# A change to a kernel

A Trainium2 kernel in raw Bass. Each change is traced through the code before it is run; then its result is given, and at the end why.

## The inputs

From the reference program:

~~~python
D_MODEL = 1024
BATCH = 1
SEQ = 512
DEPTH = 2
DEC_BATCH = 1
DEC_SEQ = 32
PAST_LEN = 256
CHUNK = 64
HEAD_DIM = 64
H_A = 8
H_B = 4
H_C = 16
D_A = H_A * HEAD_DIM
D_B = H_B * 2 * HEAD_DIM
D_C = H_C * HEAD_DIM
IN_AB = 3 * D_A + 3 * D_B
IN_C = 3 * D_C + H_C
A_LEFT_CHUNKS = 8
A_PAST = A_LEFT_CHUNKS * CHUNK
A_BAND = A_PAST + CHUNK
REL_CLIP = 128
D_FF = 2816
N_SUB = 3
MACARON_W = 0.5
Q_BLOCK = 128
EPS = 1e-6
NEG_INF = -1e30
FORGET_BIAS_INIT = 3.0
ATTN_SCALE = HEAD_DIM ** -0.5
kernel_name = 'hybrid_chunk_stream_encoder_step'
_drawn_inputs = setup_inputs
def setup_inputs(seed: int = 0) -> dict:
    key = jax.random.key(seed)
    ks = jax.random.split(key, 32)
    n_even = (DEPTH + 1) // 2
    n_odd = DEPTH // 2
    a_win = min(A_PAST, PAST_LEN)
    def nrm(k, shape, s):
        return jax.random.normal(k, shape, jnp.float32) * s
    return {
        'x_prompt': nrm(ks[0], (BATCH, SEQ, D_MODEL), 1.0),
        'x_sample': nrm(ks[1], (DEC_BATCH, DEC_SEQ, D_MODEL), 1.0),
        'c_prompt': nrm(ks[2], (BATCH, D_MODEL), 1.0),
        'c_sample': nrm(ks[3], (DEC_BATCH, D_MODEL), 1.0),
        'cache_a_k': nrm(ks[4], (n_even, DEC_BATCH, a_win, H_A, HEAD_DIM), 1.0),
        'cache_a_v': nrm(ks[5], (n_even, DEC_BATCH, a_win, H_A, HEAD_DIM), 1.0),
        'cache_b_k': nrm(ks[6], (n_even, DEC_BATCH, PAST_LEN, H_B, 2 * HEAD_DIM), 1.0),
        'cache_b_v': nrm(ks[7], (n_even, DEC_BATCH, PAST_LEN, H_B, 2 * HEAD_DIM), 1.0),
        'cache_c_k': nrm(ks[8], (n_odd, DEC_BATCH, PAST_LEN, H_C, HEAD_DIM), 1.0),
        'cache_c_v': nrm(ks[9], (n_odd, DEC_BATCH, PAST_LEN, H_C, HEAD_DIM), 1.0),
        'cache_c_logf': jax.nn.log_sigmoid(FORGET_BIAS_INIT + nrm(ks[10], (n_odd, DEC_BATCH, PAST_LEN, H_C), 1.0)),
        'w_ada': nrm(ks[11], (DEPTH, D_MODEL, 3 * N_SUB * D_MODEL), 0.1 * D_MODEL ** -0.5),
        'b_ada': nrm(ks[12], (DEPTH, 3 * N_SUB * D_MODEL), 0.02),
        'norm_pre': 1.0 + nrm(ks[13], (DEPTH, N_SUB, D_MODEL), 0.05),
        'norm_post': 1.0 + nrm(ks[14], (DEPTH, N_SUB, D_MODEL), 0.05),
        'ffn_w_gate': nrm(ks[15], (DEPTH, 2, D_MODEL, D_FF), D_MODEL ** -0.5),
        'ffn_w_up': nrm(ks[16], (DEPTH, 2, D_MODEL, D_FF), D_MODEL ** -0.5),
        'ffn_w_down': nrm(ks[17], (DEPTH, 2, D_FF, D_MODEL), D_FF ** -0.5),
        'w_in_ab': nrm(ks[18], (n_even, D_MODEL, IN_AB), D_MODEL ** -0.5),
        'w_out_ab': nrm(ks[19], (n_even, D_A + D_B, D_MODEL), (D_A + D_B) ** -0.5),
        'relpos_a': nrm(ks[20], (n_even, H_A, 2 * REL_CLIP + 1), 0.2),
        'lambda_b': nrm(ks[21], (n_even, 4, HEAD_DIM), 0.1),
        'subln_b': 1.0 + nrm(ks[22], (n_even, 2 * HEAD_DIM), 0.05),
        'w_in_c': nrm(ks[23], (n_odd, D_MODEL, IN_C), D_MODEL ** -0.5),
        'b_f': FORGET_BIAS_INIT + nrm(ks[24], (n_odd, H_C), 0.5),
        'w_out_c': nrm(ks[25], (n_odd, D_C, D_MODEL), D_C ** -0.5),
    }
def setup_inputs(seed=0):
    import zlib
    import numpy as np
    out = dict(_drawn_inputs(seed))
    spreads = {}
    factors = {'relpos_a': 2.927}
    for name, (base, spread) in spreads.items():
        noise = np.random.default_rng([zlib.crc32(name.encode()), seed]).standard_normal(out[name].shape)
        drawn = base * np.exp(spread * noise) if base else spread * noise
        out[name] = __import__('jax').numpy.asarray(drawn.astype(out[name].dtype))
    for name, factor in factors.items():
        out[name] = (out[name] * factor).astype(out[name].dtype)
    return out
~~~

## The kernel

This version passes the check below. Parts that the changes do not touch are left out, as marked.

~~~python
from contextlib import ExitStack
import numpy as np
import concourse.bass as bass
from concourse import mybir
F32 = mybir.dt.float32
F32R = mybir.dt.float32r
I32 = mybir.dt.int32
ALU = mybir.AluOpType
ACT = mybir.ActivationFunctionType
AX = mybir.AxisListType
P = 128
DM = 1024
KT = DM // P
# ... lines 14 to 19 stand in the diff
HD = 64
REL = 128
NSUB = 6
# ... lines 23 to 25 left out
PSLOTS = 4
NRAW, NREG = 4, 3
KIND = ["ffn", "ab", "ffn", "ffn", "c", "ffn"]
JOB = 512
JOB_U = 4
JB = JOB // P
START = (0, 2, 1, 3)
# ... lines 33 to 35 left out
DCH = ((0, 8), (8, 7), (15, 7))
ONCE = {"ffn": 6, "ab": 2, "c": 2}
POOL_X = {"ffn": (4, 5, 6, 7), "ab": (6, 7), "c": (6, 7)}
# ... lines 39 to 41 left out
GU_JOBS = {0: {f: 4 + i for i, f in enumerate((4, 6, 8, 10, 12, 14, 16, 18))},
# ... lines 43 to 47 left out
JOB_ORDER = list(START) + list(range(4, NJOB))
JOB_POS = {n: i for i, n in enumerate(JOB_ORDER)}
# ... lines 50 to 71 left out
    def load(self, name, tiles, split=True, hl=None):
# ... lines 73 to 90 left out
    def step(self, name, halves):
        self.done += 1
        for a in halves:
            self.count[name, a] = self.done
# ... lines 95 to 102 left out
        both = [(("d", j, m, c), (0, 1)) for m in range(6) for c in range(3)] + [(("d", j, 6, 0), (0, 1))]
        late = [("d", j, 6, 1), ("d", j, 6, 2), ("d", j, 7, 0), ("d", j, 7, 1), ("d", j, 7, 2)]
    else:
        both = [(("o", j, m), (0, 1)) for m in range(2)]
        late = [("o", j, m) for m in range(2, KT)]
    return both, [(u, (0,)) for u in late], [(u, (1,)) for u in late]
# ... lines 109 to 117 left out
    for j, kind in enumerate(KIND):
# ... lines 119 to 158 left out
def program(nc, ins, outs):
# ... lines 160 to 164 left out
    U = ws.units
# ... lines 166 to 177 left out
    rel_scratch = nc.dram_tensor("rel_scratch", (8, P, 384), F32, kind="Internal").ap()
# ... lines 179 to 193 left out
    with ExitStack() as ctx:
        def sem(name):
            return ctx.enter_context(nc.semaphore(name))
        cursor = [((nc.sbuf_base + 63) // 64) * 64]
        def sb_at(name, shape, dt, offset):
            return nc.alloc_sbuf_tensor_at(name, shape, dt, offset=offset)
        def size(shape):
            return int(np.prod(shape[1:])) * 4
        def sb(name, shape, dt=F32):
            t = sb_at(name, shape, dt, cursor[0])
            cursor[0] += (size(shape) + 31) // 32 * 32
            return t
# ... lines 206 to 213 left out
        y = sb_at("y", [P, KT, TOK], F32, h_at)
        pre = sb_at("pre", [P, KT, TOK], F32, lo_at)
        work = sb("work", [P, 2, TOK])
# ... lines 217 to 226 stand in the diff
        causal = sb("causal", [P, P])
        eps = sb("eps", [P, 1])
# ... lines 229 to 231 left out
        norms = sb("norms", [P, 2, NSUB, KT])
        ada_b = sb("ada_b", [P, 2, 9 * KT])
# ... lines 234 to 240 stand in the diff
        row_inv = sb("row_inv", [P, 10])
# ... lines 242 to 252 left out
        def slots(kind, n, at, cols=P):
# ... lines 254 to 311 left out
        lin = ctx.enter_context(nc.psum_tensor("lin", [P, 4, 512], F32))
        ps_s = ctx.enter_context(nc.psum_tensor("ps_s", [P, 2, 512], F32))
        ps_t = ctx.enter_context(nc.psum_tensor("ps_t", [P, 512], F32))
        ps_o = ctx.enter_context(nc.psum_tensor("ps_o", [P, 512], F32))
# ... lines 316 to 319 left out
        def half(a):
            return slice(a * HALF, (a + 1) * HALF)
        def groups(a):
# ... lines 323 to 338 stand in the diff
        start_in = [sem(f"start_in{k}") for k in range(JOB_U * len(START))]
# ... lines 340 to 354 left out
        x_copied = sem("x_copied")
# ... lines 356 to 362 left out
        sq_done = sem("sq_done")
        sq_added = sem("sq_added")
        xy_done = sem("xy_done")
# ... lines 366 to 371 stand in the diff
        y_norm = sem("y_norm")
        x_done_p = sem("x_done_p")
        x_done_v = sem("x_done_v")
        pre_done = sem("pre_done")
# ... lines 376 to 380 left out
        job_coef = sem("job_coef")
# ... lines 382 to 465 left out
        def stages(emit, kind, after_first=None):
# ... lines 467 to 505 left out
        def rstd_at(j, a, n):
            return 2 + 4 * j + 2 * a + n if j + 1 < NSUB else 2 + 4 * j + a + n
# ... lines 508 to 616 left out
        def _(pool):
# ... lines 618 to 639 left out
            def cross(j, m, a):
                n = last_before(j, m, a)
                xs, ys, total = x[:, m, half(a)], y[:, m, half(a)], sums[:, a, 2, :]
                pool.wait_ge(y_done, n + 1)
                if m == 0:
                    nc.gpsimd.tensor_tensor(total, xs, ys, ALU.mult).then_inc(xy_added, 1)
                    return
                pool.wait_ge(xy_added, n - 1)
                nc.gpsimd.tensor_tensor(xy[:, half(n % 2)], xs, ys, ALU.mult).then_inc(xy_done, 1)
                xy_n[0] += 1
                pool.wait_ge(xy_done, xy_n[0])
                pool.wait_ge(xy_added, n)
# ... lines 652 to 661 stand in the diff
                    pool.wait_ge(y_norm, 2 * KT * j + KT * a + m + 1)
                    nc.gpsimd.tensor_tensor(x[:, m, half(a)], x[:, m, half(a)], y[:, m, half(a)], ALU.add)\
                        .then_inc(x_done_p, 1)
            def ffn_end(j):
                last = j + 1 == NSUB
# ... lines 667 to 680 left out
            def mixer_end(j, kind):
                for m in range(2):
                    cross(j, m, 0)
                    cross(j, m, 1)
# ... lines 685 to 699 stand in the diff
            def kv(st):
                if st.st < 8:
                    n = who(st.kind, st.st)
                    pool.wait_ge(pv_done, st.at("pv"))
# ... lines 704 to 741 left out
        def _(pe):
# ... lines 743 to 746 left out
            def chunk(name, halves, out, hi, lo, k0=0, first=True, last=True, gradual=None, mid=None):
# ... lines 748 to 750 left out
                w_h, w_l = slot_hi[u["hl"]], slot_lo[u["hl"]]
# ... lines 752 to 759 stand in the diff
                                                 start=first and k == 0 and n == 0,
                                                 stop=last and k == u["tiles"] - 1 and n == 2)
                m.then_inc(unit_done, 1)
# ... lines 763 to 770 stand in the diff
# ... lines 771 to 780 left out
            def first_cols(i):
                pe.wait_ge(rows_out, i + 1)
                out = job_cols(START[i])
                for b in range(JB):
# ... lines 785 to 810 stand in the diff
                pe.wait_ge(y_done, end)
            def head(j, kind):
                names = head_order(kind, j)
                prev = j - 1
                for a in (0, 1):
# ... lines 816 to 824 stand in the diff
                            base = ITEMS * ffn_index(j)
                            b = item_banks(item)[int(up)][0]
                            if item >= 2:
# ... lines 828 to 833 stand in the diff
                            k = name[3] if name[0] == "q" else None
                            b = 1 if k is None else (0, 2, 3)[k]
# ... lines 836 to 843 left out
            def gate_up(j):
                base = ITEMS * ffn_index(j)
                sums_at = {f + 2: n for f, n in GU_JOBS[j].items()}
                for i in range(2 * HEAD, ITEMS):
                    f = items_gu[i][0]
                    for up, name in enumerate((("g", j, f), ("u", j, f))):
# ... lines 850 to 856 stand in the diff
                groups_of = out_order(kind, j)
                for part, group in enumerate(groups_of):
                    for i, (name, halves) in enumerate(group):
                        m = name[2]
                        c = name[3] if kind == "ffn" else 0
                        for a in halves:
                            if c == 0:
                                if m >= 2:
                                    pe.wait_ge(sq_done, last_before(j, m - 2, a) + 1)
                                    pe.wait_ge(y_done, last_before(j, m - 2, a) + 1)
                                elif kind == "ffn":
                                    pe.wait_ge(prod_done if m else gate_read, base + ITEMS)
                        if kind == "ffn" and m == 0:
# ... lines 870 to 879 stand in the diff
            pe.wait_ge(const_in, 16 * 6)
            nc.tensor.transpose(ps_s[:, 0, 0:16], c_rows[:], ident[0:16, 0:16])
            nc.tensor.transpose(ps_s[:, 0, 16:112], norm_rows[:], ident[0:96, 0:96]).then_inc(const_tr, 1)
            nc.tensor.transpose(ps_s[:, 1, 0:72], ada_rows[:, 0, :], ident[0:72, 0:72])
            nc.tensor.transpose(ps_s[:, 1, 72:144], ada_rows[:, 1, :], ident[0:72, 0:72]).then_inc(const_tr, 1)
            pe.wait_ge(x_in, 32)
            for m in range(KT):
                if m >= 2:
                    pe.wait_ge(x_copied, m - 1)
                for t in range(QT):
                    nc.tensor.transpose(lin[:, 2 * (m % 2), t * P:(t + 1) * P], x_nat[:, t, m * P:(m + 1) * P], ident[:])
                nc.tensor.transpose(lin[:, 2 * (m % 2) + 1, 0:DEC], x_nat[0:DEC, QT, m * P:(m + 1) * P],
                                    ident[0:DEC, 0:DEC]).then_inc(xt_ps, 1)
# ... lines 893 to 895 left out
# ... lines 896 to 906 stand in the diff
            first_cols(3)
            def stage(st):
# ... lines 909 to 912 left out
                def lin_chunk(s, part_half):
                    k, part = divmod(s, 4)
# ... lines 915 to 925 left out
                    if kt == KT - 1:
                        m.then_inc(unit_done, 1)
                        steps[0] += 1
                        assert ws.count[u["name"], 0] == steps[0], u["name"]
# ... lines 930 to 936 stand in the diff
                    elif step == 9:
                        pe.wait_ge(kv_evac, evs + 2)
                        src = vT[:, :]
# ... lines 940 to 953 left out
                def scores(j):
                    t, hh = order[j]
                    par, r = st.par, rows(order[j][0])
                    hs = slice(HD * hh, HD * hh + HD)
                    q0 = t * P if t < QT else SEQ
# ... lines 959 to 964 stand in the diff
# ... lines 965 to 1055 left out
            for j, kind in enumerate(KIND):
# ... lines 1057 to 1059 left out
                else:
# ... lines 1061 to 1073 left out
                    if kind == "ab":
                        for hd in range(4):
# ... lines 1076 to 1082 left out
                            nc.tensor.transpose(ps_s[:, 1, 0:DEC], b_nat[0:DEC, hd, QT, :],
                                                ident[0:DEC, 0:DEC]).then_inc(ot_ps, 1)
                    pe.wait_ge(o_lo_done, off["c"]["ot"] if kind == "ab" else off["c"]["ot"] + 40)
# ... lines 1086 to 1091 stand in the diff
                    pe.wait_ge(x_done_p, by_pool)
# ... lines 1093 to 1102 left out
        def _(act):
            def split(name):
                u = U[name]
                act.wait_ge(raw_in[u["slot"]], u["landed"])
                if u["hl_prev"] is not None:
                    act.wait_ge(unit_done, ws.after(u["hl_prev"]))
                dst = slot_hi[u["hl"]]
                nc.scalar.activation(dst[:, 0:u["tiles"], :], raw[:, u["slot"], 0:u["tiles"], 0:dst.shape[-1]], ACT.Copy)\
                    .then_inc(hi_done, 1)
            def half_split(u, part):
# ... lines 1113 to 1117 left out
                nc.scalar.activation(slot_hi[u["hl"]][:, t, :], raw[:, u["slot"], t, :], ACT.Copy)\
                    .then_inc(hi_done if part else hi_half, 1)
            def take(j, m, a):
                n = last_before(j, m, a)
# ... lines 1122 to 1152 stand in the diff
                    act.wait_ge(job_coef, JOB_POS[6 * j + m // JB] + 1)
                    for g, c in groups(a):
                        k = nc.scalar.activation(h_hi[:, m, c], pre[:, m, c], ACT.Identity,
                                                 bias=co_shift[:, j % 2, m, g:g + 1], scale=1.0)
                    k.then_inc(h_hi_done, 1)
            def gate(j, i):
# ... lines 1159 to 1163 left out
                elif j > 0:
                    act.wait_ge(sq_added, out_total(j - 1))
# ... lines 1166 to 1174 left out
            def load_table(n, func):
                nc.scalar.activation(warm[:, n:n + 1], eps[:, 0:1], func)
            def tail_ffn(j):
                nxt = None if j + 1 == NSUB else head_order(KIND[j + 1], j + 1)
# ... lines 1179 to 1216 stand in the diff
                    hidden(0, 0, range(4, KT))
# ... lines 1218 to 1224 stand in the diff
                act.wait_ge(job_summed, len(START))
# ... lines 1226 to 1289 left out
            for m in range(KT):
                act.wait_ge(x_copied, m + 1)
                if m >= 3:
                    act.wait_ge(x_summed, m - 2)
                nc.scalar.activation(sums[:, :, 0, :] if m == 0 else two(work[:, m % 2, :]), two(x[:, m, :]),
                                     ACT.Square).then_inc(x_squared, 1)
            def rows_of(i):
                act.wait_ge(rows_ps, i + 1)
                nc.scalar.activation(start_rows(i), start_bank(i)[:, :], ACT.Copy).then_inc(rows_out, 1)
            act.wait_ge(lam_done, 2)
            nc.scalar.activation(lam[:, 2:4], lam[:, 0:2], ACT.Exp).then_inc(lam_done, 1)
            rows_of(0)
# ... lines 1302 to 1308 stand in the diff
            rows_of(3)
            def first_stage(st, evac, empty_turn):
                j = st.j
                if st.kind == "c":
# ... lines 1313 to 1319 stand in the diff
                for k in range(3):
# ... lines 1321 to 1438 left out
        def _(dve):
            def split(name):
                u = U[name]
                dve.wait_ge(hi_done, u["idx"] + 1)
                w_h, w_l = slot_hi[u["hl"]], slot_lo[u["hl"]]
                nc.vector.tensor_tensor(w_l[:, 0:u["tiles"], :], raw[:, u["slot"], 0:u["tiles"], 0:w_l.shape[-1]],
                                        w_h[:, 0:u["tiles"], :].bitcast(F32), ALU.subtract).then_inc(lo_done, 1)
# ... lines 1446 to 1458 left out
            def step(ins):
                ins.then_inc(coef, 1)
                coef_n[0] += 1
                dve.wait_ge(coef, coef_n[0])
# ... lines 1463 to 1484 left out
            def coefs(n):
# ... lines 1486 to 1488 left out
                def spread(a):
                    return a.rearrange("p (k o) -> p k o", o=1).broadcast_to([P, JB, 2])
                bias = spread(ada_b[:, j // 3, f0:f0 + JB])
                dve.wait_ge(job_summed, JOB_POS[n] + 1)
                src = job_cols(n).rearrange("p (k g) -> p k g", g=2)
                if kind == 0:
                    nc.vector.tensor_tensor(co_shift[:, par, tiles, :], src, bias, ALU.add).then_inc(job_coef, 1)
# ... lines 1496 to 1498 left out
                if kind == 1:
                    nc.vector.scalar_tensor_tensor(co_scale[:, par, tiles, :], co_tmp[:], 1.0, gain, ALU.add, ALU.mult)\
                        .then_inc(job_coef, 1)
                    return
# ... lines 1503 to 1547 stand in the diff
            def inputs(j, a, tiles):
                for m in tiles:
                    if m < KT:
                        xs = x[:, m, half(a)]
                        if j > 0:
                            by_pool, by_dve = x_adds(j - 1, a, m)
                            if m in POOL_X[KIND[j - 1]]:
                                dve.wait_ge(x_done_p, by_pool)
                            else:
                                dve.wait_ge(y_norm, 2 * KT * (j - 1) + KT * a + m + 1)
# ... lines 1558 to 1571 stand in the diff
                        p = m - 1
                        dve.wait_ge(h_hi_done, 2 * KT * j + KT * a + m)
                        for g, c in groups(a):
                            k = nc.vector.scalar_tensor_tensor(h_lo[:, p, c], pre[:, p, c], co_shift[:, j % 2, p, g:g + 1],
                                                               h_hi[:, p, c].bitcast(F32), ALU.add, ALU.subtract)
                        k.then_inc(h_lo_done, 1)
            def product(j, i):
# ... lines 1579 to 1582 left out
                nc.vector.tensor_tensor(hidden_work(i), hidden_work(i), gate_out(i, True), ALU.mult).then_inc(prod_done, 1)
# ... lines 1584 to 1591 left out
            def tail_ffn(j):
                nxt = None if j + 1 == NSUB else head_order(KIND[j + 1], j + 1)
# ... lines 1594 to 1596 left out
                if nxt is None:
# ... lines 1598 to 1601 left out
                    invert(rstd_at(j, 1, 1), 1, 0)
                    new_x(j, 1, range(KT))
# ... lines 1604 to 1619 stand in the diff
                        dve.wait_ge(y_norm, 2 * KT * j + KT * a + m + 1)
                        nc.vector.tensor_tensor(x[:, m, half(a)], x[:, m, half(a)], y[:, m, half(a)], ALU.add)\
                            .then_inc(x_done_v, 1)
            def tail_mixer(j):
# ... lines 1624 to 1651 stand in the diff
                product(j, 0)
# ... lines 1653 to 1718 left out
            for m in range(KT + 1):
                if m < KT:
                    dve.wait_ge(xt_ps, m + 1)
                    nc.vector.tensor_copy(x[:, m, 0:SEQ], lin[:, 2 * (m % 2), :])
                    nc.vector.tensor_copy(x[:, m, SEQ:TOK], lin[:, 2 * (m % 2) + 1, 0:DEC]).then_inc(x_copied, 1)
# ... lines 1724 to 1730 left out
            lam_p = xy[:, 0:2 * HD].rearrange("p (a d) -> p a d", a=2)
            nc.vector.tensor_tensor(lam_p, lam_in[:, 0:4:2, :], lam_in[:, 1:4:2, :], ALU.mult).then_inc(lam_done, 1)
            dve.wait_ge(lam_done, 1)
# ... lines 1734 to 1740 stand in the diff
            step(nc.vector.tensor_scalar(sub_g[:], sub_g[:], 1.0 - LAM_INIT, None, ALU.mult))
# ... lines 1742 to 1756 left out
            def first_stage(st):
                j = st.j
                if st.kind == "c":
# ... lines 1760 to 1766 stand in the diff
                    step(nc.vector.memset(rel_bias[0:HD, :, 2 * P - HD:2 * P], NEG))
                    step(nc.vector.tensor_copy(dist[:], dist_i[:]))
# ... lines 1769 to 1773 left out
            def stage(st):
                order, att = st.order, st.att
                lag = 3 if att == "b" else 2
                def add_bias(j):
                    t, hh = order[j]
                    r, n = rows(t), keys(t)
                    dst = probs[0:r, j % PSLOTS, :]
# ... lines 1781 to 1814 left out
                def invert(j):
                    r = rows(order[j][0])
                    dve.wait_ge(exp_done, st.at("s") + j + 1)
                    nc.vector.reciprocal(row_inv[0:r, j:j + 1], row_sum[0:r, j:j + 1]).then_inc(inv_done, 1)
# ... lines 1819 to 1828 left out
                def take(j, q):
                    t, hh = order[j]
                    r = rows(t)
                    dve.wait_ge(pv_done, st.at("pv") + q + 1)
                    if att == "b":
                        nc.vector.tensor_copy(b_nat[0:r, st.tile_of(-1), t, :], ps_o[0:r, (q % 2) * P:(q % 2) * P + P])\
                            .then_inc(o_read, 1)
                        return
                    nq = q // 2
                    if nq >= 2:
                        dve.wait_ge(ot_ps, st.at("ot") + nq - 1)
                    dve.wait_ge(inv_done, st.at("s") + j + 1)
                    nc.vector.tensor_scalar(o_nat[0:r, nq % 2, HD * hh:HD * hh + HD],
                                            ps_o[0:r, (q % 2) * P:(q % 2) * P + HD], row_inv[0:r, j:j + 1],
                                            None, ALU.mult).then_inc(o_read, 1)
# ... lines 1844 to 1871 left out
            def forget_gate():
# ... lines 1873 to 1878 left out
                def logits(a):
                    dve.wait_ge(fl_in, 32)
# ... lines 1881 to 1887 stand in the diff
                dve.wait_ge(fl_act, 1)
                fl(nc.vector.tensor_scalar(u_t[:], e_t[:], 1.0, None, ALU.add))
# ... lines 1890 to 1951 left out
def kernel(**inputs):
# ... lines 1953 to 1956 left out
    for name in _INS:
        a = np.ascontiguousarray(inputs[name])
        arrays[f"in_{name}"] = a
        ins.append(nc.dram_tensor(f"in_{name}", a.shape, mybir.dt.from_np(a.dtype), kind="ExternalInput").ap())
# ... lines 1961 to 1964 left out
~~~

## The check

Each version is built for the chip and then run in the instruction-level simulator with its race detector on. The run must end, and the outputs must be finite and agree with the reference within bounds. A version can fail by a data race, a semaphore race, a deadlock, NaN or inf, wrong values, a read of memory that it has not written, or a refusal by the build. The simulator fills memory that was never written with NaN and refuses most reads of bytes that still belong to an earlier tile.

## Change 1, to the kernel above

~~~diff
--- before.py
+++ after.py
@@ -14,6 +14,8 @@
 SEQ, DEC, PAST = 512, 32, 256
 TOK = SEQ + DEC
 HALF = TOK // 2
+NG = 4
+GT = HALF // NG
 QT = SEQ // P
 D_FF = 2816
 FT = D_FF // P
@@ -217,10 +219,13 @@
         sums_at = cursor[0]
         sums = sb("sums", [P, 2, 3, HALF])
         xy = sb("xy", [P, TOK])
-        mean_x = sb("mean_x", [P, TOK])
+        mean_c = sb("mean_c", [P, 2, GT])
         acc_at = cursor[0]
-        rstd = sb("rstd", [P, 2, 2, HALF])
-        acc = sb_at("acc", [P, 2, JOB], F32, acc_at)
+        acc = sb("acc", [P, 2, JOB])
+        rstd = sb_at("rstd", [P, 2, HALF], F32, acc_at)
+        root = sb_at("root", [P, 2, 2, GT], F32, acc_at + size([1, 2, HALF]))
+        q_c = sb_at("q_c", [P, 2, GT], F32, acc_at + size([1, 2, HALF]) + size([1, 2, 2, GT]))
+        assert size([1, 2, HALF]) + size([1, 6, GT]) <= size([1, 2, JOB])
         ident = sb("ident", [P, P])
         sel = sb("sel", [P, 2])
         mean_w = sb("mean_w", [P, P])
@@ -234,7 +239,6 @@
         co_scale = sb("co_scale", [P, 2, KT, 2])
         co_shift = sb("co_shift", [P, 2, KT, 2])
         co_gate = sb("co_gate", [P, 2, KT, 2])
-        co_gate2 = sb("co_gate2", [P, 2, KT, 2])
         co_tmp = sb("co_tmp", [P, JB, 2])
         neg_max = sb("neg_max", [P, 10])
         row_sum = sb("row_sum", [P, 10])
@@ -323,16 +327,19 @@
             return ((0, slice(0, HALF)),) if a == 0 else ((0, slice(HALF, SEQ)), (1, slice(SEQ, TOK)))
         def two(ap):
             return ap.rearrange("p (a n) -> p a n", a=2)
-        def stat_banks():
-            return ps_s[:, 0, 0:HALF], ps_s[:, 1, 0:HALF], ps_t[:, 0:HALF]
+        def stat(b):
+            return ps_s[:, 0, b * GT:(b + 1) * GT]
+        def root_bank(j, a, n):
+            return ps_s[:, 1, 0:HALF] if n == 1 or (j < 0 and a == 1) else ps_t[:, 0:HALF]
         def start_bank(i):
-            return (ps_o, ps_t)[i % 2]
+            return (ps_o, lin[:, 1, :], lin[:, 2, :], lin[:, 3, :])[i]
         def start_rows(i):
             return start_w[:, JOB_U * i, 0, :]
         def job_cols(n):
-            return (ps_o, ps_t)[JOB_POS[n] % 2][:, 0:2 * JB]
+            i = JOB_POS[n]
+            return (start_bank(i) if i < len(START) else (ps_o, ps_t)[i % 2])[:, 0:2 * JB]
         def square_slot(i):
-            return work[:, i // 2 % 2, half(i % 2)]
+            return two(work[:, i % 2, :])
         def coef_of(n):
             return n // 6, n % 6 // 2, slice(JB * (n % 2), JB * (n % 2) + JB)
         raw_in = [sem(f"raw_in{k}") for k in range(NRAW)]
@@ -366,6 +373,8 @@
         xy_added = sem("xy_added")
         mean_done = sem("mean_done")
         std_done = sem("std_done")
+        root_done = sem("root_done")
+        spread_done = sem("spread_done")
         rstd_done = sem("rstd_done")
         var_step = sem("var_step")
         var_done = sem("var_done")
@@ -652,10 +661,10 @@
                 nc.gpsimd.tensor_tensor(total, total, xy[:, half(n % 2)], ALU.add).then_inc(xy_added, 1)
             xy_n = [0]
             def norm_y(j, a, tiles):
-                pool.wait_ge(rstd_done, rstd_at(j, a, 1))
+                pool.wait_ge(rstd_done, 2 * j + a + 1)
                 for m in tiles:
                     pool.wait_ge(y_done, last_before(j, m, a) + 1)
-                    nc.gpsimd.tensor_tensor(y[:, m, half(a)], y[:, m, half(a)], rstd[:, a, 0, :], ALU.mult)\
+                    nc.gpsimd.tensor_tensor(y[:, m, half(a)], y[:, m, half(a)], rstd[:, a, :], ALU.mult)\
                         .then_inc(y_norm, 1)
             def add_x(j, a, tiles):
                 for m in tiles:
@@ -685,15 +694,15 @@
                 for m in range(2, KT):
                     cross(j, m, 0)
                 cross(j, 2, 1)
+                norm_y(j, 0, range(0, 2))
                 cross(j, 3, 1)
-                norm_y(j, 0, range(0, 3))
+                norm_y(j, 0, range(2, 5))
                 cross(j, 4, 1)
-                norm_y(j, 0, range(3, 6))
+                norm_y(j, 0, range(5, KT))
+                add_x(j, 0, POOL_X[kind][0:1])
                 cross(j, 5, 1)
-                norm_y(j, 0, range(6, KT))
-                add_x(j, 0, POOL_X[kind][0:1])
+                add_x(j, 0, POOL_X[kind][1:])
                 cross(j, 6, 1)
-                add_x(j, 0, POOL_X[kind][1:])
                 cross(j, 7, 1)
                 norm_y(j, 1, range(KT))
                 add_x(j, 1, POOL_X[kind])
@@ -752,8 +761,8 @@
                 for k in range(u["tiles"]):
                     if gradual is not None:
                         pe.wait_ge(h_lo_done, gradual + k + 1)
-                    if mid is not None and k == mid[0]:
-                        mid[1]()
+                    if mid is not None and k in mid:
+                        mid[k]()
                     for n, (w, mv) in enumerate(((w_h, hi), (w_h, lo), (w_l, hi))):
                         for a in halves:
                             m = nc.tensor.matmul(out[a], w[:, k, :], mv[:, k0 + k, half(a)],
@@ -763,8 +772,8 @@
                 steps[0] += 1
                 assert ws.count[name, halves[0]] == steps[0], (name, halves, steps[0])
             def first_rows(i):
-                if i >= 2:
-                    pe.wait_ge(job_coef, i - 1)
+                if i == 1:
+                    pe.wait_ge(x_copied, KT)
                 bank_i = start_bank(i)
                 for k in range(JOB_U):
                     pe.wait_ge(start_in[JOB_U * i + k], 16)
@@ -785,26 +794,42 @@
                     m = nc.tensor.matmul(out[:, 2 * b:2 * b + 2], start_rows(i)[:, b * P:(b + 1) * P], sel4[:],
                                          start=True, stop=True)
                 m.then_inc(job_summed, 1)
-            def sum_job(n):
+            def sum_job(n, j):
                 pe.wait_ge(acc_folded, JOB_POS[n] + 1 - len(START))
                 pe.wait_ge(job_coef, JOB_POS[n] - 1)
+                pe.wait_ge(pre_done, 2 * KT * (j + 1))
                 out = job_cols(n)
                 for b in range(JB):
                     m = nc.tensor.matmul(out[:, 2 * b:2 * b + 2], acc[:, 0, b * P:(b + 1) * P], sel[:],
                                          start=True, stop=True)
                 m.then_inc(job_summed, 1)
+            def group_sums(a, b):
+                for g in range(NG):
+                    m = nc.tensor.matmul(stat(b)[32 * g:32 * g + 32, :], mean_w[:, 0:32],
+                                         sums[:, a, b, g * GT:(g + 1) * GT], start=True, stop=True)
+                return m
             def mean(j, a):
                 end = last_before(j, KT - 1, a) + 1
-                kinds = 1 if j + 1 == NSUB else 3
                 pe.wait_ge(sq_added, end)
-                if kinds == 3:
+                if j + 1 < NSUB:
                     pe.wait_ge(xy_added, end)
                     pe.wait_ge(var_done, 2 + 2 * j + a)
                 else:
                     pe.wait_ge(std_done, rstd_at(j, a, 0))
-                for b in range(kinds):
-                    m = nc.tensor.matmul(stat_banks()[b], mean_w[:], sums[:, a, b, :], start=True, stop=True)
+                for b in range(3 if j + 1 < NSUB else 1):
+                    m = group_sums(a, b)
                 m.then_inc(mean_done, 1)
+            def spread(j, a, n):
+                pe.wait_ge(root_done, rstd_at(j, a, n) if j >= 0 else a + 1)
+                if n == 1:
+                    pe.wait_ge(rstd_done, 2 * j + a)
+                elif j >= 0:
+                    pe.wait_ge(pre_done, 2 * KT * (j + 1) + KT * a)
+                for g in range(NG):
+                    m = nc.tensor.matmul(root_bank(j, a, n)[:, g * GT:(g + 1) * GT],
+                                         ident[:, 32 * g:32 * g + 1].broadcast_to([P, P]), root[:, a, n - 1, :],
+                                         start=True, stop=True)
+                m.then_inc(spread_done, 1)
             def bank_free(j, b):
                 end = last_before(j, KT - 2 + b // 2, b % 2) + 1
                 pe.wait_ge(sq_done, end)
@@ -816,9 +841,8 @@
                     for i, name in enumerate(names):
                         mid = None
                         if a == 0 and j > 0:
-                            at = (0, 5) if KIND[prev] == "ffn" else (1, 2)
-                            if at[0] == i:
-                                mid = (at[1], lambda: mean(prev, 1))
+                            mid = {0: {4: lambda: mean(prev, 1)},
+                                   1: {1: lambda: spread(prev, 1, 1), 7: lambda: spread(prev, 1, 2)}}.get(i)
                         if kind == "ffn":
                             item = HEAD * a + i // 2
                             up = name[0] == "u"
@@ -828,6 +852,8 @@
                                 pe.wait_ge(prod_done if up else gate_read, base + item - 1)
                             elif j > 0:
                                 bank_free(prev, b)
+                            elif up:
+                                pe.wait_ge(job_coef, len(START))
                             out = {a: bank(b)}
                         else:
                             ev = Stage(kind, 0).ev() - 3
@@ -850,7 +876,7 @@
                         pe.wait_ge(prod_done if up else gate_read, base + i)
                         chunk(name, (0, 1), {a: lin[:, item_banks(i)[up][a], 0:HALF] for a in (0, 1)}, h_hi, h_lo)
                         if not up and f in sums_at:
-                            sum_job(sums_at[f])
+                            sum_job(sums_at[f], j)
             def project(j, kind):
                 base = ITEMS * ffn_index(j)
                 sums_behind = {f + 4: n for f, n in DN_JOBS[j].items()} if kind == "ffn" else {}
@@ -870,10 +896,16 @@
                             pe.wait_ge(act_lo_done, base + HEAD + sum(DCH[c]))
                         out = {a: bank(2 * (m % 2) + a) for a in halves}
                         src = (act_hi, act_lo) if kind == "ffn" else (o_hi, o_lo)
+                        mid = None
+                        if part == 2:
+                            mid = {1: {4: lambda: spread(j, 0, 1)}}
+                            if j + 1 < NSUB:
+                                mid[2] = {4 if kind == "ffn" else 2: lambda: spread(j, 0, 2)}
+                            mid = mid.get(i)
                         chunk(name, halves, out, *src, k0=DCH[c][0] if kind == "ffn" else 0, first=c == 0,
-                              last=kind != "ffn" or c == len(DCH) - 1)
+                              last=kind != "ffn" or c == len(DCH) - 1, mid=mid)
                         if part == 0 and i in sums_behind:
-                            sum_job(sums_behind[i])
+                            sum_job(sums_behind[i], j)
                         if part == 2 and i == 0:
                             mean(j, 0)
             pe.wait_ge(pool_const, 14)
@@ -896,11 +928,15 @@
             pe.wait_ge(vec_const, 2)
             pe.wait_ge(x_summed, KT - 1)
             for a in (0, 1):
-                nc.tensor.matmul(ps_s[:, a, 0:HALF], mean_w[:], sums[:, a, 0, :], start=True, stop=True)\
-                    .then_inc(mean_done, 1)
+                for g in range(NG):
+                    m = nc.tensor.matmul(stat(a)[32 * g:32 * g + 32, :], mean_w[:, 0:32],
+                                         sums[:, a, 0, g * GT:(g + 1) * GT], start=True, stop=True)
+                m.then_inc(mean_done, 1)
             pe.wait_ge(sel4_done, 1)
             first_cols(0)
             first_cols(1)
+            for a in (0, 1):
+                spread(-1, a, 2)
             first_rows(2)
             first_rows(3)
             first_cols(2)
@@ -930,7 +966,7 @@
                 def turn(step):
                     new, base = st.new, st.at("tr")
                     if st.st == 0 and step == 5:
-                        pe.wait_ge(var_done, 2 * st.j + 2)
+                        pe.wait_ge(pre_done, 2 * KT * (st.j + 1))
                     if step == 5:
                         pe.wait_ge(kv_evac, evs + 1)
                         src = kT[:, new, :]
@@ -959,6 +995,7 @@
                     if j == 0:
                         pe.wait_ge(kv_evac, evs)
                         pe.wait_ge(tr_out, st.at("tr"))
+                        pe.wait_ge(rstd_done, 2 * st.j)
                     if j >= 2:
                         pe.wait_ge(s_added, st.at("s") + j - 1)
                     lhs = qT[hs, par, q0:q0 + r]
@@ -1086,6 +1123,7 @@
                     pe.wait_ge(kv_evac, Stage(kind, 8).ev())
                 project(j, kind)
             mean(NSUB - 1, 1)
+            spread(NSUB - 1, 1, 1)
             for n, (a, t) in enumerate(nat_order):
                 for h in range(1 if t < 2 else 2):
                     by_pool, by_dve = x_adds(NSUB - 1, h, 4 * a + 3)
@@ -1122,31 +1160,39 @@
                 i = n - 2 * KT * j
                 act.wait_ge(unit_done, ws.count[item_unit(j, m), a])
                 src = bank(2 * (m % 2) + a)
+                gated = j + 1 < NSUB
                 if m == 0:
                     act.wait_ge(mean_done, 2 + 2 * j)
-                    dst = sums[:, a, 0, :]
+                    dst = sums[:, a, 0:2, :]
+                    act.wait_ge(job_coef, JOB_POS[6 * j + 5] + 1)
                 else:
-                    if i >= 4:
-                        act.wait_ge(sq_added, n - 3)
+                    if i >= 2:
+                        act.wait_ge(sq_added, n - 1)
                     dst = square_slot(i)
-                nc.scalar.activation(dst, src, ACT.Square).then_inc(sq_done, 1)
-                if m == 0:
-                    act.wait_ge(job_coef, JOB_POS[6 * j + 5] + 1)
-                for g, c in groups(a):
-                    k = nc.scalar.activation(y[:, m, c], src[:, c.start - a * HALF:c.stop - a * HALF], ACT.Identity,
+                k = nc.scalar.activation(dst[:, 0, :], src, ACT.Square)
+                cols = [(g, c, slice(c.start - a * HALF, c.stop - a * HALF)) for g, c in groups(a)]
+                if gated:
+                    for g, _, h in cols:
+                        k = nc.scalar.activation(dst[:, 1, h], src[:, h], ACT.Square, scale=co_gate[:, j % 2, m, g:g + 1])
+                k.then_inc(sq_done, 1)
+                for g, c, h in cols:
+                    k = nc.scalar.activation(y[:, m, c], src[:, h], ACT.Identity,
                                              scale=co_gate[:, j % 2, m, g:g + 1], bias=zero[:, 0:1])
                 k.then_inc(y_done, 1)
             def std_out(j, a):
                 act.wait_ge(mean_done, 2 + 2 * j + a + 1)
                 if a == 0 and KIND[j] == "ffn":
                     act.wait_ge(job_summed, len(jobs_by(j)))
-                nc.scalar.activation(rstd[:, a, 0, :], stat_banks()[0], ACT.Sqrt, bias=eps[:, 0:1]).then_inc(std_done, 1)
+                nc.scalar.activation(root[:, a, 0, :], stat(0), ACT.Sqrt, bias=eps[:, 0:1]).then_inc(std_done, 1)
             def jobs_by(j):
                 return list(START) + [n for q in range(j + 1) if q in GU_JOBS for n in
                                       list(GU_JOBS[q].values()) + list(DN_JOBS[q].values())]
             def std_x(j, a):
                 act.wait_ge(var_done, 2 + 2 * j + a + 1)
-                nc.scalar.activation(rstd[:, a, 1, :], mean_x[:, half(a)], ACT.Sqrt, bias=eps[:, 0:1]).then_inc(std_done, 1)
+                nc.scalar.activation(root[:, a, 1, :], mean_c[:, a, :], ACT.Sqrt, bias=eps[:, 0:1]).then_inc(std_done, 1)
+            def rstd_out(j, a):
+                act.wait_ge(spread_done, rstd_at(j, a, 1))
+                nc.scalar.activation(rstd[:, a, :], root_bank(j, a, 1), ACT.Copy).then_inc(rstd_done, 1)
             def hidden(j, a, tiles):
                 for m in tiles:
                     act.wait_ge(pre_done, 2 * KT * j + KT * a + m + 1)
@@ -1179,38 +1225,46 @@
                 take(j, 6, 0)
                 take(j, 7, 0)
                 std_out(j, 0)
+                rstd_out(j, 0)
                 take(j, 6, 1)
                 if nxt is None:
                     take(j, 7, 1)
                     std_out(j, 1)
+                    rstd_out(j, 1)
                     return
+                std_x(j, 0)
                 split(nxt[0])
-                std_x(j, 0)
+                hidden(j + 1, 0, range(0, 2))
                 split(nxt[1])
-                hidden(j + 1, 0, range(0, 3))
+                hidden(j + 1, 0, range(2, 4))
                 take(j, 7, 1)
-                hidden(j + 1, 0, range(3, KT))
+                hidden(j + 1, 0, range(4, KT))
                 split(nxt[2])
                 std_out(j, 1)
+                rstd_out(j, 1)
+                std_x(j, 1)
             def tail_mixer(j):
                 nxt = head_order(KIND[j + 1], j + 1)
                 for m in range(2, KT):
                     take(j, m, 0)
+                take(j, 2, 1)
                 std_out(j, 0)
-                take(j, 2, 1)
+                rstd_out(j, 0)
+                std_x(j, 0)
                 take(j, 3, 1)
-                std_x(j, 0)
+                hidden(j + 1, 0, range(0, 2))
                 take(j, 4, 1)
-                hidden(j + 1, 0, range(0, 2))
                 split(nxt[0])
+                hidden(j + 1, 0, range(2, 4))
                 take(j, 5, 1)
-                hidden(j + 1, 0, range(2, 4))
                 split(nxt[1])
+                hidden(j + 1, 0, range(4, KT))
                 take(j, 6, 1)
-                hidden(j + 1, 0, range(4, KT))
                 split(nxt[2])
                 take(j, 7, 1)
                 std_out(j, 1)
+                rstd_out(j, 1)
+                std_x(j, 1)
             def head_ffn(j):
                 if j == 0:
                     load_table(0, ACT.Silu)
@@ -1218,7 +1272,6 @@
                     split(("u", 0, 0))
                     split(("g", 0, 1))
                 else:
-                    std_x(j - 1, 1)
                     load_table(2 * j, ACT.Silu)
                 if j == 5:
                     act.wait_ge(lf_stored, 32)
@@ -1302,7 +1355,7 @@
             rows_of(1)
             for a in (0, 1):
                 act.wait_ge(var_done, a + 1)
-                nc.scalar.activation(rstd[:, a, 1, :], mean_x[:, half(a)], ACT.Sqrt, bias=eps[:, 0:1]).then_inc(std_done, 1)
+                nc.scalar.activation(root[:, a, 1, :], mean_c[:, a, :], ACT.Sqrt, bias=eps[:, 0:1]).then_inc(std_done, 1)
             hidden(0, 0, range(0, 4))
             split(("g", 0, 0))
             rows_of(2)
@@ -1313,7 +1366,6 @@
                     split(("q", j, 0, 2))
                 for k in range(3):
                     evac(k, 0)
-                std_x(j - 1, 1)
                 hidden(j, 1, range(KT))
                 if st.kind == "c":
                     forget_act()
@@ -1503,45 +1555,33 @@
                 g = co_gate[:, par, tiles, :]
                 step(nc.vector.scalar_tensor_tensor(g, co_tmp[:], 1.0, gain, ALU.add, ALU.mult))
                 if KIND[j] == "ffn":
-                    step(nc.vector.tensor_scalar(g, g, 0.5, None, ALU.mult))
-                nc.vector.tensor_tensor(co_gate2[:, par, tiles, :], g, g, ALU.mult).then_inc(job_coef, 1)
+                    nc.vector.tensor_scalar(g, g, 0.5, None, ALU.mult).then_inc(job_coef, 1)
+                else:
+                    dve.sem_inc(job_coef, 1)
             def add_squares(j, m, a):
                 n = last_before(j, m, a)
-                i = n - 2 * KT * j
-                plain, gated = sums[:, a, 0, :], sums[:, a, 1, :]
-                src = plain if m == 0 else square_slot(i)
                 dve.wait_ge(sq_done, n + 1)
-                dve.wait_ge(sq_added, n)
-                if j + 1 < NSUB:
-                    if m == 0:
-                        dve.wait_ge(job_coef, JOB_POS[6 * j + 5] + 1)
-                    for g, c in groups(a):
-                        c = slice(c.start - a * HALF, c.stop - a * HALF)
-                        gg = co_gate2[:, j % 2, m, g:g + 1]
-                        if m == 0:
-                            k = nc.vector.tensor_scalar(gated[:, c], src[:, c], gg, None, ALU.mult)
-                        else:
-                            k = nc.vector.scalar_tensor_tensor(gated[:, c], src[:, c], gg, gated[:, c], ALU.mult, ALU.add)
-                if m > 0:
-                    k = nc.vector.tensor_tensor(plain, plain, src, ALU.add)
-                elif j + 1 == NSUB:
+                if m == 0:
                     dve.sem_inc(sq_added, 1)
                     return
-                k.then_inc(sq_added, 1)
+                dve.wait_ge(sq_added, n)
+                kinds = slice(0, 2 if j + 1 < NSUB else 1)
+                total = sums[:, a, kinds, :]
+                nc.vector.tensor_tensor(total, total, square_slot(n - 2 * KT * j)[:, kinds, :], ALU.add)\
+                    .then_inc(sq_added, 1)
             def invert(count, a, n):
                 dve.wait_ge(std_done, count)
-                nc.vector.reciprocal(rstd[:, a, n, :], rstd[:, a, n, :]).then_inc(rstd_done, 1)
+                nc.vector.reciprocal(root[:, a, n, :], root[:, a, n, :]).then_inc(root_done, 1)
             var_n = [0]
             def var(ins):
                 ins.then_inc(var_step, 1)
                 var_n[0] += 1
                 dve.wait_ge(var_step, var_n[0])
             def new_mean(j, a):
-                _, gated, cross = stat_banks()
-                r, q, mx = rstd[:, a, 0, :], sums[:, a, 0, :], mean_x[:, half(a)]
-                dve.wait_ge(rstd_done, rstd_at(j, a, 1))
-                var(nc.vector.tensor_tensor(q, gated, r, ALU.mult))
-                var(nc.vector.scalar_tensor_tensor(q, cross, 2.0, q, ALU.mult, ALU.add))
+                r, q, mx = root[:, a, 0, :], q_c[:, a, :], mean_c[:, a, :]
+                dve.wait_ge(root_done, rstd_at(j, a, 1))
+                var(nc.vector.tensor_tensor(q, stat(1), r, ALU.mult))
+                var(nc.vector.scalar_tensor_tensor(q, stat(2), 2.0, q, ALU.mult, ALU.add))
                 var(nc.vector.tensor_tensor(q, q, r, ALU.mult))
                 var(nc.vector.tensor_tensor(q, q, mx, ALU.add))
                 nc.vector.tensor_scalar(mx, q, 0.0, None, ALU.max).then_inc(var_done, 1)
@@ -1558,14 +1598,15 @@
                                 nc.vector.tensor_tensor(xs, xs, y[:, m, half(a)], ALU.add).then_inc(x_done_v, 1)
                                 dve.wait_ge(x_done_v, by_dve)
                         if m == 0:
-                            dve.wait_ge(rstd_done, a + 1 if j == 0 else rstd_at(j - 1, a, 2))
+                            dve.wait_ge(spread_done, a + 1 if j == 0 else rstd_at(j - 1, a, 2))
                         if m % JB == 0:
                             dve.wait_ge(job_coef, JOB_POS[6 * j + 2 + m // JB] + 1)
                         if m == 0 and a == 0 and j > 0 and KIND[j - 1] == "ffn":
                             dve.wait_ge(unit_done, ws.after(("d", j - 1, 6, 2)))
                         for g, c in groups(a):
                             k = nc.vector.scalar_tensor_tensor(pre[:, m, c], x[:, m, c], co_scale[:, j % 2, m, g:g + 1],
-                                                               rstd[:, a, 1, c.start - a * HALF:c.stop - a * HALF],
+                                                               root_bank(j - 1, a, 2)[:, c.start - a * HALF:
+                                                                                      c.stop - a * HALF],
                                                                ALU.mult, ALU.mult)
                         k.then_inc(pre_done, 1)
                     if m > 0:
@@ -1604,16 +1645,18 @@
                     return
                 new_mean(j, 0)
                 add_squares(j, 6, 1)
-                split(nxt[0])
                 invert(rstd_at(j, 0, 2), 0, 1)
                 inputs(j + 1, 0, range(0, 2))
+                split(nxt[0])
+                inputs(j + 1, 0, range(2, 4))
                 split(nxt[1])
-                inputs(j + 1, 0, range(2, 4))
+                inputs(j + 1, 0, range(4, 6))
                 add_squares(j, 7, 1)
-                inputs(j + 1, 0, range(4, KT + 1))
+                inputs(j + 1, 0, range(6, KT + 1))
                 split(nxt[2])
                 invert(rstd_at(j, 1, 1), 1, 0)
                 new_mean(j, 1)
+                invert(rstd_at(j, 1, 2), 1, 1)
             def new_x(j, a, tiles):
                 for m in tiles:
                     if m not in POOL_X[KIND[j]]:
@@ -1624,28 +1667,26 @@
                 nxt = head_order(KIND[j + 1], j + 1)
                 for m in range(2, KT):
                     add_squares(j, m, 0)
+                add_squares(j, 2, 1)
                 invert(rstd_at(j, 0, 1), 0, 0)
                 new_mean(j, 0)
-                add_squares(j, 2, 1)
+                invert(rstd_at(j, 0, 2), 0, 1)
                 add_squares(j, 3, 1)
-                invert(rstd_at(j, 0, 2), 0, 1)
+                inputs(j + 1, 0, range(0, 2))
                 add_squares(j, 4, 1)
-                inputs(j + 1, 0, range(0, 2))
                 split(nxt[0])
+                inputs(j + 1, 0, range(2, 4))
                 add_squares(j, 5, 1)
-                inputs(j + 1, 0, range(2, 4))
                 split(nxt[1])
-                inputs(j + 1, 0, range(4, 6))
+                inputs(j + 1, 0, range(4, KT + 1))
                 add_squares(j, 6, 1)
-                inputs(j + 1, 0, range(6, KT + 1))
                 split(nxt[2])
                 add_squares(j, 7, 1)
                 invert(rstd_at(j, 1, 1), 1, 0)
                 new_mean(j, 1)
+                invert(rstd_at(j, 1, 2), 1, 1)
             def head_ffn(j):
                 split(("u", j, 1))
-                if j > 0:
-                    invert(rstd_at(j - 1, 1, 2), 1, 1)
                 inputs(j, 1, range(0, 2))
                 split(("g", j, 2))
                 inputs(j, 1, range(2, 4))
@@ -1734,7 +1775,7 @@
             nc.vector.tensor_reduce(lam[:, 0:2], lam_p, AX.X, ALU.add).then_inc(lam_done, 1)
             for a in (0, 1):
                 dve.wait_ge(mean_done, a + 1)
-                nc.vector.tensor_copy(mean_x[:, half(a)], ps_s[:, a, 0:HALF]).then_inc(var_done, 1)
+                nc.vector.tensor_copy(mean_c[:, a, :], stat(a)).then_inc(var_done, 1)
             dve.wait_ge(lam_done, 3)
             step(nc.vector.tensor_tensor(lam[:, 4:5], lam[:, 3:4], lam[:, 2:3], ALU.subtract))
             step(nc.vector.tensor_scalar(lam[:, 7:8], lam[:, 4:5], -LAM_INIT, None, ALU.add))
@@ -1760,7 +1801,6 @@
                     split(("q", j, 0, 2))
                     forget_gate()
                 else:
-                    invert(rstd_at(j - 1, 1, 2), 1, 1)
                     inputs(j, 1, range(KT + 1))
                     dve.wait_ge(rel_loaded, 16 * 8)
                     dve.wait_ge(pool_const, 15)
@@ -1881,7 +1921,6 @@
                     dve.wait_ge(unit_done, ws.count[("f", 4), a])
                     fl(nc.vector.tensor_scalar(z_t[:, half(a)], lin[0:16, 1, 0:HALF], bf_col[:, 0:1], None, ALU.add))
                 logits(0)
-                invert(rstd_at(3, 1, 2), 1, 1)
                 inputs(4, 1, range(KT + 1))
                 logits(1)
                 fl(nc.vector.scalar_tensor_tensor(e_t[:], z_t[:], -1.0, z_t[:], ALU.mult, ALU.min))
~~~

### Trace

1. The hunks in order:
- NG=4 and GT=272/4=68.
- `mean_x`, `rstd` and `acc` are resized; `root` and `q_c` are new, aliased on `acc`; `co_gate2` goes.
- `stat_banks` becomes `stat` (68-column pieces of bank `ps_s[:,0]`) and `root_bank` (`ps_s[:,1]` or `ps_t`). The start jobs move to `ps_o` and `lin` banks 1 to 3. `square_slot` covers 544 columns.
- New semaphores are `root_done` and `spread_done`.
- Pool: new `rstd_done` count and mixer order.
- PE: `mid` dictionary, `first_rows` wait, `sum_job` wait, `group_sums`, `spread`, head/project insertions, start sums, turn and score waits.
- ACT: `take` also makes the gated square; `rstd_out` is new; tails are reordered.
- DVE: `coefs` ending, `add_squares`, `invert`, `new_mean`, `inputs` reading PSUM, tails, start copies.

2. Space. `acc` is 2*512*4 = 4096 B. Over it lie `rstd` 2176, `root` 1088 and `q_c` 544, in all 3808 B, so the assert holds. The alias with `acc` existed before. ACT's first new write waits `job_summed` in `std_out` for a==0. Jobs in the other direction follow `pre_done`: a pre tile with a=1 needs `spread_done` (root has been read) and y_norm (rstd has been read). `sum_job` waits `pre_done` 2*KT*(j+1), which also protects `ps_t`. The start of accumulation into `acc` is left out.

3. Shapes. `stat(b)[32*g:32*g+32,:]` takes `mean_w[:,0:32]` (M=32) and 68 moving columns. The output starts at partitions 0/32/64/96, the column-tile positions that the Trainium skill's TensorE page allows. All four quadrants are written, so all 128 partitions of `mean_c` and `root` are finite. `spread` uses column 32g of `ident`, repeated 128 times, so every output row is root row 32g, in columns 68g to 68g+67. Four of these fill 272 columns. Three stats end at column 204 of 512. In `new_mean`, each instruction has only one PSUM input, `stat(1)` or `stat(2)`, and in `inputs` only `root_bank` is PSUM. These are legal.

4. Counts. `root_done` gets 2 at the start, then (0,1),(0,2),(1,1),(1,2) per block. `rstd_at(0,0,1)`=3, `rstd_at(0,1,2)`=6, `rstd_at(5,0,1)`=23, `rstd_at(5,1,1)`=24. PE spreads in that same order. `rstd_done` becomes 2j+a+1, as `norm_y` expects. The score wait 2*st.j is the count after both halves of block j-1. These close.

5. Square slots. At i=2, `work[:,0]` is new. At i=4 the wait `sq_added >= n-1` covers the add of i=2. At i=15 it covers i=13. For m==0, ACT writes sums kinds 0 and 1 after `mean_done >= 2+2j`, so the earlier mean has read them. DVE's two `sem_inc`s for m==0 are in sequence, and the previous block's adds precede them through `mean_done`, which PE gave after `sq_added` end. In `coefs`, `step` waits for the final gate write before `sem_inc(job_coef)`. These close.

6. Does the PE block itself inside a unit? In the FFN tail, unit (6,1) is followed by `mean(j,0)`; unit (6,2) at k=4 waits the first root, and unit (7,0) at k=4 the second. ACT has `std_out`, `rstd_out`, `take(6,1)`, `std_x` before any next split. DVE does `add_squares(6,1)` before its second invert, and unit (6,2) ends before that is needed. No cycle.
Mixer: o3 at k=4 and o4 at k=2. ACT does `take(2,1)`, `std_out`, `rstd_out`, `std_x`, then `take(3,1)`. Pool does cross(2,1), norm 0-1, cross(3,1), norm 2-4, cross(4,1), norm 5-7. Hidden 4-7 needs x tile 7, which Pool adds after cross(5,1); ACT has `take(5,1)` before that hidden. No cycle. In the FFN, hidden 2-3 now precedes `take(7,1)`; Pool's `ffn_end` order is left out, so that part is not settled.

7. Next head. mean(prev,1) at unit 0, k=4, then spreads at unit 1, k=1 and k=7. ACT's `std_out(1)` follows hidden 4-7 and split 2; `rstd_out(1)` needs the k=1 spread, and `std_x(1)` comes next and feeds k=7. DVE inverts in the same order. No cycle in the printed lines. `turn` step 5 waits `pre_done`, which frees `ps_t`.

8. Start jobs. `first_rows(1)` waits `x_copied` KT, so lin banks 1 to 3 have been read. The first `up` unit waits `job_coef` 4 before lin banks with coefficients are reused; item 0's gate bank is left out. The DVE position of the first inverts is left out too.

9. Start sums. Before, PE wrote `ps_s[:, a, 0:HALF]`: bank 0 for a=0 and bank 1 for a=1. Now each a writes four matmuls to `stat(a)`, then `m.then_inc(mean_done, 1)`. `stat(0)` is `ps_s[:,0,0:68]` and `stat(1)` is `ps_s[:,0,68:136]`: one 2 KiB bank. Is DVE's read of the first ordered against PE's write of the second? DVE: `dve.wait_ge(mean_done, a + 1)` then `tensor_copy(mean_c[:, a, :], stat(a))`. With a=0 it may run once `mean_done`=1. PE at that point goes straight to the four a=1 matmuls; its loop has no wait, and the waits before it are `vec_const` and `x_summed`. The next PE wait that depends on `var_done` is `root_done` in `spread(-1,0,2)`, after all eight matmuls.

10. The bytes are disjoint, so is it harmless? The PSUM page says TensorE writing and VectorE reading one bank × quadrant at once collide even at disjoint columns. The copy reads all four quadrants and the a=1 matmuls write all four. So the pair is unordered and conflicts by bank.

11. Compare the later uses. `mean` gives one increment after all three kinds, and mean(j,1) waits `var_done`, so it cannot overlap `new_mean(j,0)`. `spread` also increments once, after its fourth matmul, and reuse of its bank waits `rstd_done` or `pre_done`. Of these, only the start loop splits one bank over two increments. `ps_o` in attention also has two halves in one bank, but the PE waits there are left out, so this says nothing either way.

12. Weighing. Algebra, counts and tail orders close on the printed lines. The one clear fault is step 9: a PE write into `ps_s` bank 0 beside DVE's read of that bank, with no wait between, at the start of the kernel. It exists on every schedule as missing order; a check by bytes alone would miss it. The FFN order of step 6 remains a smaller risk. The forecast is a data race through a PSUM bank conflict.

Verdict before the run: it fails with a data race (chance of passing: 38 in 100).

### Result

The version failed with a data race.

~~~text
PsumBankConflict: PSUM bank conflict (core 0): DVE READ(ps_s) and the earlier PE WRITE(ps_s) both use PSUM bank 4, partitions 0-31, and nothing orders them: the earlier instruction is PE instruction #65 and engine DVE is only synchronized with PE instructions through #64.
Prior Instruction I-2157 :  PE Matmult out=[dt.float32@ps_s_set+68:[[1024, 32], [1, 68]]] in=[dt.float32@sums_58_set+816:[[1632, 128], [1, 68]], dt.float32@mean_w_67_set:[[128, 128], [1, 32]]] start_tensor_calc=True stop_tensor_calc=True tile_size=(128, 32) tile_position=(0, 0) 
Current Instruction I-25772 : DVE TensorCopy wait:S[mean_done]>=1 out=[dt.float32@mean_c_60_set:[[136, 128], [1, 68]]] in=[dt.float32@ps_s_set:[[1024, 128], [1, 68]]]  update:S[var_done]++1
~~~

## Trying a fix

Step 9 found it: PE #65, at `ps_s_set+68` on partitions 0-31, is the first a=1 matmul. DVE's copy waits `mean_done` 1, so it knows PE only through #64. One bank needs both groups complete before either read, so DVE must wait for 2.

~~~diff
--- before.py
+++ after.py
@@ -1775,5 +1775,5 @@
             nc.vector.tensor_reduce(lam[:, 0:2], lam_p, AX.X, ALU.add).then_inc(lam_done, 1)
             for a in (0, 1):
-                dve.wait_ge(mean_done, a + 1)
+                dve.wait_ge(mean_done, 2)
                 nc.vector.tensor_copy(mean_c[:, a, :], stat(a)).then_inc(var_done, 1)
             dve.wait_ge(lam_done, 3)
~~~

All eight start matmuls precede the second `mean_done` increment, so both copies follow every write to that bank. PE issues the groups without needing `var_done` between them, so no cycle arises and totals stay the same. The next write to the bank, `mean(0, 0)`, waits `var_done` 2. A fault hidden behind this one, in the start banks, the `acc` alias or the left-out FFN order, is the remaining risk; passing is more likely than not. Chance of passing: 69 in 100.

The patched version passed the check.

The run confirms that the wait for 2 clears the conflict, and under this check no second failure stood behind it; it was not run on a chip. The patch cures the fault. The try's "One bank needs both groups complete before either read" and "DVE must wait for 2" are too strong: PE could instead wait `var_done` 1 before the a=1 group, and the copy of half 0 would then not need half 1 complete first. Either order keeps half 0's copy and half 1's matmuls apart.

## Why change 1 failed

The rule that decides is the Trainium skill's PSUM page: two engines collide on one bank × 32-partition quadrant, even at disjoint columns; the checker applies it. Before the change half a was written to `ps_s[:, a, 0:HALF]`, a bank of its own, so one increment per half was enough. On a chip an overlap would raise `PSUM_COLLISION` and can give wrong data; whether the two meet in time there was not run.

The trace in hindsight. The forecast was right; steps 9 and 10 decided it.

Step 1 errs in one detail that does not bear on the fault: `acc` is not resized. It stays `[P, 2, JOB]`, and only its allocation changes from `sb_at` to `sb`.

Step 2 names the `job_summed` wait in `std_out` for ACT's first new write over `acc`, but the start's `Sqrt` into `root` comes earlier and waits `var_done` instead; this does not bear on the fault either. Step 2 left the start of accumulation into `acc` open, as it said. Steps 6 and 8 rested partly on left-out lines (`ffn_end`, item 0's gate bank, the first inverts). The patched version differs from the failing one only in that wait, so under this check those doubts did not lead to a failure.

To carry over. When a change packs results that had separate PSUM banks into one bank, check every wait that releases a reader after part of the TensorE writes: on trn2 the accesses of any two of TensorE, VectorE and ScalarE to one bank × quadrant must be ordered, even where the columns are disjoint.
